# A change to a kernel

A Trainium2 kernel in Tile. Each change is traced through the code before it is run; then its result is given, and at the end why.

## The inputs

From the reference program:

~~~python
D_MODEL = 1024
BATCH = 1
SEQ = 1024
DEPTH = 1
DEC_BATCH = 8
DEC_SEQ = 8
PAST_LEN = 8192
PAGE_SIZE = 128
HEAD_DIM = 64
N_RET_HEADS = 8
RET_WIDTH = N_RET_HEADS * HEAD_DIM
N_SWA_HEADS = 8
N_SWA_KV = 2
SWA_GROUP = N_SWA_HEADS // N_SWA_KV
SWA_WIDTH = N_SWA_HEADS * HEAD_DIM
SWA_KV_WIDTH = N_SWA_KV * HEAD_DIM
MIX_WIDTH = RET_WIDTH + SWA_WIDTH
IN_WIDTH = 4 * RET_WIDTH + SWA_WIDTH + 2 * SWA_KV_WIDTH
D_FF = 4 * D_MODEL
WINDOW = 128
RET_CHUNK = 128
EPS = 1e-6
NEG_INF = -1e30
kernel_name = "hymba_retention_swa_sink_decode_step"
_drawn_inputs = setup_inputs
def setup_inputs(seed: int = 0) -> dict:
    key = jax.random.key(seed)
    ks = jax.random.split(key, 14)
    wb = min(WINDOW, PAST_LEN)
    f32 = jnp.float32
    return {
        "x_prompt": jax.random.normal(ks[0], (BATCH, SEQ, D_MODEL), f32),
        "x_sample": jax.random.normal(ks[1], (DEC_BATCH, DEC_SEQ, D_MODEL), f32),
        "state_ret": 0.5 * jax.random.normal(ks[2], (DEC_BATCH, N_RET_HEADS, HEAD_DIM, HEAD_DIM), f32),
        "cache_swa_k": jax.random.normal(ks[3], (DEC_BATCH, wb, N_SWA_KV, HEAD_DIM), f32),
        "cache_swa_v": jax.random.normal(ks[4], (DEC_BATCH, wb, N_SWA_KV, HEAD_DIM), f32),
        "norm_mix_gain": 1.0 + 0.02 * jax.random.normal(ks[5], (D_MODEL,), f32),
        "w_in": jax.random.normal(ks[6], (D_MODEL, IN_WIDTH), f32) * D_MODEL ** -0.5,
        "q_norm_gain": 1.0 + 0.02 * jax.random.normal(ks[7], (HEAD_DIM,), f32),
        "k_norm_gain": 1.0 + 0.02 * jax.random.normal(ks[8], (HEAD_DIM,), f32),
        "attn_sinks": jax.random.normal(ks[9], (N_SWA_HEADS,), f32),
        "w_out": jax.random.normal(ks[10], (MIX_WIDTH, D_MODEL), f32) * MIX_WIDTH ** -0.5,
        "norm_ffn_gain": 1.0 + 0.02 * jax.random.normal(ks[11], (D_MODEL,), f32),
        "w_up": jax.random.normal(ks[12], (D_MODEL, D_FF), f32) * D_MODEL ** -0.5,
        "w_down": jax.random.normal(ks[13], (D_FF, D_MODEL), f32) * D_FF ** -0.5,
    }
def setup_inputs(seed=0):
    import zlib
    import numpy as np
    out = dict(_drawn_inputs(seed))
    spreads = {}
    factors = {'q_norm_gain': 8.0, 'k_norm_gain': 2.961, 'norm_ffn_gain': 3.255, 'attn_sinks': 8.0}
    for name, (base, spread) in spreads.items():
        noise = np.random.default_rng([zlib.crc32(name.encode()), seed]).standard_normal(out[name].shape)
        drawn = base * np.exp(spread * noise) if base else spread * noise
        out[name] = __import__('jax').numpy.asarray(drawn.astype(out[name].dtype))
    for name, factor in factors.items():
        out[name] = (out[name] * factor).astype(out[name].dtype)
    return out
~~~

## The kernel

This version passes the check below. Parts that the changes do not touch are left out, as marked.

~~~python
from contextlib import ExitStack
from itertools import chain
import numpy as np
import concourse.bass as bass
import concourse.tile as tile
from concourse import mybir
from concourse._compat import with_exitstack
F32 = mybir.dt.float32
F32R = mybir.dt.float32r
AF = mybir.ActivationFunctionType
ALU = mybir.AluOpType
AX = mybir.AxisListType
PSUM = bass.MemoryType.PSUM
DRAM = bass.MemoryType.DRAM
TC_KW = {"schedule_with_timeline_sim": True}
P = 128
WARM = 18
T = 1088
NB = 8
Q = 272
CH = ((0, 384), (384, 384), (768, 320))
EPS = 1e-6
def tok_tile(t):
    off = 960 if t == 8 else t * 128
    c = min(off // 384, 2)
    return off, c, off - CH[c][0]
@with_exitstack
def hymba_layer(ctx: ExitStack, tc: tile.TileContext, a: dict, o: dict):
    nc = tc.nc
    const = ctx.enter_context(tc.tile_pool(name="const", bufs=1))
    front = ExitStack()
    slots = front.enter_context(tc.tile_pool(name="slots", bufs=1))
    proj = ExitStack()
    hn0x = ExitStack()
    hnp = {1: proj.enter_context(tc.tile_pool(name="hn1", bufs=1, side="right", reuse_waits="tile"))}
    ring = proj.enter_context(tc.tile_pool(name="ring", bufs=2, side="right", reuse_waits="tile"))
    hnp[2] = proj.enter_context(tc.tile_pool(name="hn2", bufs=1, side="right", reuse_waits="tile"))
    hnp[0] = hn0x.enter_context(tc.tile_pool(name="hn0", bufs=1, side="right", reuse_waits="tile"))
    scratch = ctx.enter_context(tc.tile_pool(name="scratch", bufs=1, space=DRAM))
    def slot(i, dt, name):
        return slots.tile([P, 3072], dt, tag=f"s{i}", name=name)
    def slot3(i, dt, name, cw):
        return slot(i, dt, name)[:, : 8 * cw].rearrange("p (k n) -> p k n", k=8)
    def hn_tile(x, c, cw):
        t_ = hnp[c].tile([P, 8 * cw], F32R, tag=f"hn{x}{c}", name=f"hn{x}{c}")
        return t_.rearrange("p (k n) -> p k n", k=8)
    def cload(name):
        t_ = const.tile(list(a[name].shape), F32, name="c_" + name)
        nc.sync.dma_start(t_, a[name])
        return t_
    def wload(src, kk, name, lo_eng="p", parts=2, after=()):
        hi = ring.tile([P, 2048], F32R, tag="whi", name=name + "_hi")
        lo = ring.tile([P, 2048], F32R, tag="wlo", name=name + "_lo")
        n = 2048 // parts
        after = list(after)
        for h in range(2):
            raw = ring.tile([P, 1024], F32, tag="raw", name=f"{name}_raw{h}", bufs=3)
# ... lines 58 to 68 left out
    ones = const.tile([P, 64], F32, name="ones")
    nc.vector.memset(ones, 1.0)
    warm = const.tile([P, 1], F32, name="warm")
# ... lines 72 to 74 left out
    def load_x(c, k, n):
        c0, cw = CH[c]
        nc.sync.dma_start(
            xs[c][:, k : k + n, :],
            a["xT"][:, 8 * c0 + k * cw : 8 * c0 + (k + n) * cw].rearrange("p (k n) -> p k n", k=n),
        )
# ... lines 81 to 90 left out
    mhalf = const.tile([P, 1], F32, name="mhalf")
    nc.vector.memset(mhalf, -0.5)
    nsinks = const.tile([P, 9], F32, name="nsinks")
    nc.vector.tensor_scalar_mul(nsinks, sinks, -1.0)
    qg8 = const.tile([P, 1], F32, name="qg8")
    nc.vector.tensor_scalar_mul(qg8, qkg[:, 0:1], 0.125)
    halves2 = const.tile([P, 2], F32, name="halves2")
# ... lines 98 to 101 left out
    nt = attn.enter_context(tc.tile_pool(name="nt", bufs=3))
    qr_d = scratch.tile([P, 4, T], F32, name="qr_d")
    kr_d = scratch.tile([P, 4, T], F32, name="kr_d")
    r_d = scratch.tile([T], F32, name="r_d")
    g_d = scratch.tile([P, 4, T], F32, name="g_d")
    ms_hi_d = scratch.tile([P, 4, T], F32, name="ms_hi_d")
    ms_lo_d = scratch.tile([P, 4, T], F32, name="ms_lo_d")
    y_d = scratch.tile([P, 4, 4, 2, Q], F32, name="y_d")
    wd_d = {f: scratch.tile([P, 2, 512], F32, name=f"wd_d{f}") for f in range(2, 6)}
    u_d = [scratch.tile([P, 2, 2, 7, Q], F32, name=f"u_d{g}") for g in range(8)]
    def rsqrt_inplace(ap, n):
        nc.gpsimd.tensor_tensor(ap, ap, mhalf.broadcast_to([P, n]), ALU.pow)
    def split_scaled(src, gain, hi, lo):
        nc.scalar.activation(hi, src, AF.Copy, scale=gain)
        nc.vector.scalar_tensor_tensor(lo, src, gain, hi.bitcast(F32), ALU.mult, ALU.subtract)
    def square_sum(acc, src, k, nm):
        cw = src.shape[-1]
        if k == 0:
            nc.scalar.activation(acc, src, AF.Square)
        else:
            sq = nt.tile([P, 512], F32, tag="ntmp", name=f"sq{nm}_{k}")
            nc.scalar.activation(sq[:, :cw], src, AF.Square)
            nc.vector.tensor_tensor(acc, acc, sq[:, :cw], ALU.add)
    def col_sums(out, src, rhs):
        for q in range(0, 128, 32):
            nc.tensor.matmul(out[q : q + 32], src[:, q : q + 32], rhs, start=True, stop=True)
    def inv_rms(acc, offs, rst, nm):
        n = len(offs)
        ps = psB.tile([P, 512], F32, tag="t2", name="psr" + nm)
        for i, r in enumerate(offs):
            col_sums(ps[:, i : i + 1], acc[:, r : r + 128], ones[:, 0:1])
        nc.vector.tensor_scalar(rst, ps[:, :n], 1.0 / 1024.0, EPS, ALU.mult, ALU.add)
        rsqrt_inplace(rst, n)
    def spread(rst, rsb):
        nc.sync.dma_start(r_d[0:1024].rearrange("(t p) -> p t", p=128), rst[:, :8])
        nc.sync.dma_start(r_d[1024:1088].rearrange("(p t) -> p t", t=1), rst[64:128, 8:9])
        nc.sync.dma_start(rsb, r_d.unsqueeze(0).broadcast_to([P, T]))
    OFFS = ((0, 128, 256), (0, 128, 256), (0, 128, 192))
    def mm3(ps, lh, ll, rh, rl, first, last, more=False):
        nc.tensor.matmul(ps, lh, rh, start=first, stop=False, skip_group_check=more)
        nc.tensor.matmul(ps, ll, rh, start=False, stop=False, skip_group_check=more)
        return nc.tensor.matmul(ps, lh, rl, start=False, stop=last, skip_group_check=more)
    psA = front.enter_context(tc.tile_pool(name="psA", bufs=3, space=PSUM))
    psB = front.enter_context(tc.tile_pool(name="psB", bufs=2, space=PSUM))
    wps = psB.tile([P, 512], F32, tag="t3", name="wps", bufs=1)
# ... lines 147 to 150 left out
    def bank(name):
        pool, tag, n = banks[turn[0] % 8]
        turn[0] += 1
        return pool.tile([P, 512], F32, tag=tag, bufs=n, name=name)
    hn = [tuple(hn_tile(x, c, CH[c][1]) for x in "hl") for c in (2, 1, 0)][::-1]
    rst = const.tile([P, 9], F32, name="rst")
    rsb = nt.tile([P, T], F32, tag="rsb", name="rsb", bufs=1)
    def squares_of(c):
        c0, cw = CH[c]
        for k in range(8):
            square_sum(rsb[:, c0 : c0 + cw], xs[c][:, k, :], k, f"m{c}")
# ... lines 162 to 167 left out
    def proj_tok(t, w, ps):
        _, c, r = tok_tile(t)
        hi, lo = hn[c]
        for k in range(8):
            lh, ll = hi[:, k, r : r + 128], lo[:, k, r : r + 128]
            mm3(ps[:, :256], lh, ll, w[0][:, k, :], w[1][:, k, :], k == 0, k == 7)
        return ps
    sp = attn.enter_context(tc.tile_pool(name="swa", bufs=2))
    def proj_feat(w, j, c, ps):
        cw = CH[c][1]
        for k in range(8):
            lh, ll = (w[i][:, k, j * 128 : j * 128 + 128] for i in range(2))
            mm3(ps[:, :cw], lh, ll, hn[c][0][:, k, :], hn[c][1][:, k, :], k == 0, k == 7)
        return ps
# ... lines 182 to 186 left out
    q8 = sp.tile([P, 8, 4, 8], F32, tag="q8", name="q8", bufs=1)
    nc.vector.memset(q8s, 0.0)
    slopes = sp.tile([P, 8], F32, tag="slopes", name="slopes", bufs=1)
    for h in range(8):
        nc.gpsimd.memset(slopes[:, h : h + 1], -(2.0 ** -(h + 1)))
    dtab = sp.tile([P, 256], F32, tag="dtab", name="dtab", bufs=1)
    nslope = sp.tile([P, 1], F32, tag="nslope", name="nslope", bufs=1)
    for d_, s_ in ((dtab, "dtab"), (nslope, "nslope")):
        nc.sync.dma_start(d_, a[s_])
    k8 = sp.tile([P, 192], F32, tag="k8", name="k8", bufs=1)
    v8 = sp.tile([64, 128], F32, tag="v8", name="v8", bufs=1)
    rq = sp.tile([P, 8, 2, 4], F32, tag="rq", name="rq", bufs=1)
    nsl = sp.tile([P, 8, 2, 4], F32, tag="nsl", name="nsl", bufs=1)
    def inv_rms_q(c):
        t_ = slice(3 * c, min(3 * c + 3, 8))
        n = t_.stop - t_.start
        rt8 = rst[:, t_].unsqueeze(2).broadcast_to([P, n, 8])
        rqf, nslf = (v[:, t_].rearrange("p t h j -> p t (h j)") for v in (rq, nsl))
        nc.vector.tensor_tensor(rqf, rqf, rt8, ALU.mult)
        nc.vector.tensor_tensor(rqf, rqf, rt8, ALU.mult)
        nc.vector.tensor_scalar(rqf, rqf, 1.0 / 64.0, EPS, ALU.mult, ALU.add)
        rsqrt_inplace(rq[:, t_].rearrange("p t h j -> p (t h j)"), 8 * n)
        nc.vector.tensor_tensor(rqf, rqf, rt8, ALU.mult)
        nc.vector.reciprocal(nslf, rqf)
        nc.vector.tensor_tensor(nslf, nslf, slopes.unsqueeze(1).broadcast_to([P, n, 8]), ALU.mult)
    def proj_q(blk, w):
        for c, (c0, cw) in enumerate(CH):
            for jj in range(2):
                j = 2 * blk + jj
                ps = proj_feat(w, jj, c, bank("psq"))
                sq = nt.tile([P, 512], F32, tag="ntmp", name="sqq")
# ... lines 218 to 231 left out
                pr = psB.tile([P, 512], F32, tag="t2", name="prq")
# ... lines 233 to 244 left out
    kl2 = [sl8[:, 2048:3072], sp.tile([P, 1024], F32R, tag="kl", name="kl", bufs=1)]
# ... lines 246 to 250 left out
    for t in range(9):
        off, c, r0 = tok_tile(t)
        rt = rst[:, t : t + 1]
        ps = proj_tok(t, w, psA.tile([P, 512], F32, tag="mm", name="pst"))
        sq = sp.tile([P, 128], F32, tag="hsq", name="hsq")
        nc.scalar.activation(sq, ps[:, :128], AF.Square, scale=rt)
        r = sp.tile([P, 2], F32, tag="hr", name="hr")
# ... lines 258 to 261 left out
        kn = sp.tile([P, 128], F32, tag="kn", name="kn")
# ... lines 263 to 266 left out
        pt = psB.tile([P, 512], F32, tag="t2", name="ptk")[:, :128]
# ... lines 268 to 288 left out
    def softmax(s, n, sk, nsk, nm, scale=None):
        mx = sp.tile([P, 4], F32, tag="mx", name="mx" + nm)
# ... lines 291 to 294 left out
        es = sp.tile([P, 4], F32, tag="es", name="es" + nm)
        nc.vector.tensor_tensor(es, sk, mx, ALU.add)
        ss = sp.tile([P, 4], F32, tag="ss", name="ss" + nm)
# ... lines 298 to 306 left out
    def transposed(s, j0, n, nm):
        pp = psB.tile([P, 512], F32, tag="t2", name="pp" + nm)
        for g in range(4):
            nc.tensor.transpose(pp[:n, g * 128 : g * 128 + 128], s[:, g, j0 : j0 + n], ident)
        return pp
    def mix_store(mh, ml, t0, n):
        for d_, m_ in ((ms_hi_d, mh), (ms_lo_d, ml)):
            nc.sync.dma_start(d_[:, :, t0 : t0 + n], m_[:, : 4 * n].bitcast(F32).rearrange("p (g n) -> p g n", g=4))
    def swa_block(c):
        pts = []
        mh = sp.tile([P, 512], F32R, tag="mh", name=f"mh{c}")
        ml = sp.tile([P, 512], F32R, tag="ml", name=f"ml{c}")
        k0 = max(c - 1, 0) * 128
        n = 128 if c == 0 else 256
        for kv in range(2):
# ... lines 322 to 324 left out
            qx = sp.tile([P, 4, 128], F32R, tag="qx", name="qx" + nm)
# ... lines 326 to 328 left out
            st = sp.tile([P, 4, 256], F32, tag="s", name="s" + nm, bufs=3)
            s = st[:, :, 256 - n :]
            for gg in range(2):
                ps = psB.tile([P, 512], F32, tag="t1", name="sc" + nm)
# ... lines 333 to 341 left out
            pt = sp.tile([P, 2, 512], F32, tag="pt", name="pt" + nm)
# ... lines 343 to 349 left out
        po = psB.tile([P, 512], F32, tag="t3", bufs=1, name=f"po{c}")
        first = None
# ... lines 352 to 370 left out
    pr = psB.tile([P, 512], F32, tag="t2", name="prq8")
# ... lines 372 to 374 left out
    rq8 = sp.tile([P, 8], F32, tag="rq8", name="rq8", bufs=1)
    nsl8 = sp.tile([P, 4], F32, tag="nsl8", name="nsl8", bufs=1)
# ... lines 377 to 393 left out
    s8 = sp.tile([P, 4, 256], F32, tag="s", name="s8", bufs=3)[:, :, :192]
    for tt in range(2):
        ps = psB.tile([P, 512], F32, tag="t1", name="sc8")
# ... lines 397 to 415 left out
    for h, n in ((0, 128), (1, 64)):
        pp = transposed(s8, h * 128, n, "s")
        pt = nt.tile([P, 512], F32, tag="ntmp", name=f"pt8{h}")
        nc.vector.tensor_copy(pt[:n], pp[:n])
        ptv.append(pt.rearrange("p (t b k r) -> p t b k r", t=4, b=2, k=2))
    po8 = psB.tile([P, 512], F32, tag="t3", bufs=1, name="po8")
# ... lines 422 to 429 left out
    mh = sp.tile([P, 512], F32R, tag="mh", name="mhs")
    ml = sp.tile([P, 512], F32R, tag="ml", name="mls")
# ... lines 432 to 436 left out
    for blk in range(4):
        w = wload(a["w_in"][3 + blk], 8, f"wqk{blk}")
        dst = qr_d if blk < 2 else kr_d
        for j in range(2):
            m = (blk % 2) * 2 + j
            for c, (c0, cw) in enumerate(CH):
                ps = proj_feat(w, j, c, psA.tile([P, 512], F32, tag="mm", name="psf"))
                st = sp.tile([P, 384], F32, tag="qkst", name="qkst")
                nc.vector.tensor_tensor(st[:, :cw], ps[:, :cw], rsb[:, c0 : c0 + cw], ALU.mult)
                nc.sync.dma_start(dst[:, m, c0 : c0 + cw], st[:, :cw])
    for blk in range(2):
        w = wload(a["w_in"][7 + blk], 8, f"wg{blk}")
        for j in range(2):
            for c, (c0, cw) in enumerate(CH):
                ps = proj_feat(w, j, c, psA.tile([P, 512], F32, tag="mm", name="psg"))
                st = sp.tile([P, 384], F32, tag="qkst", name="gst")[:, :cw]
# ... lines 453 to 457 left out
    rp = ret.enter_context(tc.tile_pool(name="ret", bufs=2, reuse_waits="tile"))
    for tag, n in (("gt", 4), ("osq", 1), ("kd", 1)):
        for i in range(n):
            rp.tile([P, 512], F32, tag=tag, name=f"{tag}_", bufs=n)
    last_load = [None]
    def ret_load(t, homes):
        off = tok_tile(t)[0]
        qt, kt = (
            pl.tile([P, 4, 128], F32, tag=n + "8" * (t == 8), name=f"{n}{t}", bufs=bufs)
            for n, (pl, bufs) in zip(("qt", "kt"), homes)
        )
        nc.sync.dma_start(qt, qr_d[:, :, off : off + 128])
        nc.sync.dma_start(kt, kr_d[:, :, off : off + 128])
        gt = rp.tile([P, 4, 128], F32, tag="gt", name=f"gt{t}", bufs=4)
        last_load[0] = nc.sync.dma_start(gt, g_d[:, :, off : off + 128])
        return qt, kt, gt
    loaded8 = ret_load(8, ((rp, 1), (rp, 1)))
    w_v = [wload(a["w_in"][9 + i], 4, f"wv{i}") for i in range(2)]
    decs = rp.tile([P, 48], F32, tag="decs", name="decs", bufs=1)
# ... lines 477 to 482 left out
    mixtok8 = rp.tile([P, 512], F32, tag="mixtok8", name="mixtok8", bufs=1)
    state = None
    states = [rp.tile([P, 4, 2, 64], F32, tag=f"state{i}", name=f"state{i}", bufs=1) for i in range(2)]
    for st_ in states:
        nc.gpsimd.memset(st_, 0.0)
    intra = rp.tile([P, 8, 128], F32, tag="intra", name="intra", bufs=1)
    qdec = rp.tile([P, 4, 128], F32, tag="qdec", name="qdec", bufs=1)
# ... lines 490 to 502 left out
    for i in range(3):
        rp.tile([P, 512], F32, tag="rpt", name="rpt_", bufs=3)
    rv = ret.enter_context(tc.tile_pool(name="retv", bufs=2, reuse_waits="tile"))
    for tag, n in (("vt", 5), ("mt", 2), ("qd", 1)):
        for i in range(n):
            rv.tile([P, 512], F32, tag=tag, name=f"{tag}_", bufs=n)
    vts = {}
    def value_block(t):
        vt = vts[t] = vt8 if t == 8 else rv.tile([P, 512], F32, tag="vt", name=f"vtr{t}", bufs=5)
        _, c, r = tok_tile(t)
        ps = psA.tile([P, 512], F32, tag="mm", name="pst")
        for k in range(8):
            lh, ll = (x[:, k, r : r + 128] for x in hn[c])
            ins = mm3(ps, lh, ll, w_v[k // 4][0][:, k % 4, :], w_v[k // 4][1][:, k % 4, :], k == 0, k == 7)
        nc.scalar.activation(vt, ps, AF.Copy, scale=rst[:, t : t + 1])
        return ins.ins
    def scaled_keys(kt, dec, nm, tag="kd"):
        pk = psB.tile([P, 512], F32, tag="t2", name="pk" + nm)
        for p_ in range(4):
            ins = nc.tensor.transpose(pk[:, p_ * 128 : p_ * 128 + 128], kt[:, p_, :], ident)
        kd = (rv if tag == "mt" else rp).tile([P, 512], F32, tag=tag, name="kd" + nm, bufs=1 + (tag == "mt"))
        nc.vector.tensor_tensor(
            kd.rearrange("p (h d) -> p h d", h=8), pk.rearrange("p (h d) -> p h d", h=8),
            dec.unsqueeze(2).broadcast_to([P, 8, 64]), ALU.mult,
        )
        return kd, ins
    def head_norm(po, mt, rr, nm):
        nr = rr.stop - rr.start
        sq = rp.tile([P, 512], F32, tag="osq", name="osq" + nm, bufs=1)
        nc.scalar.activation(sq[rr], po[rr], AF.Square)
        r = rp.tile([P, 8], F32, tag="orr", name="orr" + nm)
        nc.vector.tensor_reduce(r[rr], sq[rr].rearrange("p (h d) -> p h d", h=8), AX.X, ALU.add)
        nc.vector.tensor_scalar(r[rr], r[rr], 1.0 / 64.0, EPS, ALU.mult, ALU.add)
        nc.gpsimd.tensor_tensor(r[rr], r[rr], mhalf[rr].broadcast_to([nr, 8]), ALU.pow)
        nc.vector.tensor_tensor(
            mt[rr].rearrange("p (h d) -> p h d", h=8), po[rr].rearrange("p (h d) -> p h d", h=8),
            r[rr].unsqueeze(2).broadcast_to([nr, 8, 64]), ALU.mult,
        )
    def retention_decode():
# ... lines 542 to 544 left out
        for hh in range(2):
            ps = psB.tile([P, 512], F32, tag="t1", name="rsr8")
# ... lines 547 to 552 left out
            pt = rp.tile([P, 4, 128], F32, tag="rpt", name="rptr8", bufs=3)
# ... lines 554 to 567 left out
        po = psB.tile([P, 512], F32, tag="t3", bufs=1, name="ror8")
# ... lines 569 to 573 left out
        pc = psB.tile([P, 512], F32, tag="t2", name="pcr8")
# ... lines 575 to 593 left out
        for p_ in range(4):
            pu = psB.tile([P, 512], F32, tag="t2", name="pur8")
# ... lines 596 to 612 left out
    def retention_block(t):
# ... lines 614 to 624 left out
        for i in range(2):
            ps = psB.tile([P, 512], F32, tag="t1", name="rs" + nm)
# ... lines 627 to 629 left out
            pt = rp.tile([P, 4, 128], F32, tag="rpt", name="rpt" + nm, bufs=3)
# ... lines 631 to 635 left out
        po = psB.tile([P, 512], F32, tag="t3", bufs=1, name="ro" + nm)
# ... lines 637 to 642 left out
        if t:
            qd = rv.tile([P, 4, 128], F32, tag="qd", name="qd" + nm, bufs=1)
# ... lines 645 to 650 left out
        pu = psB.tile([P, 512], F32, tag="t2", name="pu" + nm)
# ... lines 652 to 673 left out
        mt = rv.tile([P, 512], F32, tag="mt", name="mt" + nm)
        head_norm(po, mt, slice(0, 128), nm)
        return mt, gt
    def mix_block(t, mt, gt):
        off, c, r0 = tok_tile(t)
        d0 = 64 if t == 8 else 0
        pm = psB.tile([P, 512], F32, tag="t2", name="pm")
# ... lines 681 to 694 left out
    def pool(name, bufs=1, side=None, space=None):
        kw = {"space": space} if space else {}
        return tc.tile_pool(name=name, bufs=bufs, side=side, reuse_waits="tile", **kw)
    def halve(hi, lo, src, lo_eng):
        nc.scalar.copy(hi, src)
        lo_eng.tensor_tensor(lo, src, hi.bitcast(F32), ALU.subtract)
    def wsplit(src, tag, name, lo_eng):
        w = (mid if tag == "wb" else mw).tile([P, 2, 512], F32R, tag=tag, name=name, bufs=4)
        halve(w[:, 0, :], w[:, 1, :], src, lo_eng)
        return w
    def rawload(src, name, tag="raw", pl=None):
        if tag == "rawb":
            t_ = ope.tile([P, 4, Q], F32, tag="op" + ("6h", "2h", "2l", "5h", "5l", "6l", "1h", "1l")[kept[0] % 8], name=name)
            raw = t_.rearrange("p k n -> p (k n)")[:, :1024]
            kept[0] += 1
        else:
            raw = mw.tile([P, 1024], F32, tag=tag, name=name, bufs=3)
        nc.scalar.dma_start(raw, src)
        return raw
    mix, acc, fs, last_out = {}, {}, {}, [None]
    def mix_load(s, pl):
        for x, d_ in zip("hl", (ms_hi_d, ms_lo_d)):
            t_ = mix[s, "a" + x] = pl.tile([P, 4, 2, Q], F32R, tag="mixa" + x, name=f"mixa{x}{s}")
            nc.sync.dma_start(
                t_.bitcast(F32).rearrange("p k h n -> p k (h n)"), d_[:, :, 2 * Q * s : 2 * Q * s + 2 * Q]
            )
    def wo_pair(s, m, half):
        raw = mw.tile([P, 1024], F32, tag="raw", name=f"wo{half}{s}_{m}_raw", bufs=3)
        c0 = 512 * (half == "a")
        nc.sync.dma_start(
            raw.rearrange("p (m n) -> p m n", m=2), a["w_out"][m : m + 2, :, c0 : c0 + 512].rearrange("m p n -> p m n")
        )
        for i in range(2):
            yield wsplit(raw[:, i * 512 : i * 512 + 512], "wa", f"wo{half}{s}_{m + i}", nc.vector)
    def out_half(s, half, ps, h, w, first, last):
        for k in range(4):
            lh, ll = (w[:, i, k * 128 : k * 128 + 128] for i in range(2))
            mh, ml = (mix[s, half + x][:, k, h, :] for x in "hl")
            last_out[0] = mm3(ps, lh, ll, mh, ml, first and k == 0, last and k == 3)
    def residual(s, m, pss):
        y = om.tile([P, 2, Q], F32, tag="y", name=f"y{s}_{m}", bufs=2)
# ... lines 736 to 740 left out
        if m > 5 and s == 0:
            f = mx0.tile([P, 2, Q], F32, tag=f"f{m}", name=f"f{s}_{m}")
        else:
            f = om.tile([P, 2, Q], F32, tag=f"f{min(m, 4)}", name=f"f{s}_{m}", bufs=1 + m // 4)
        fs[s, m] = f
        nc.scalar.activation(f, y, AF.Copy, scale=g_ffn[:, m : m + 1])
        def squares():
            if m == 0:
                acc[s] = mw.tile([P, 2, Q], F32, tag="acc", name=f"acc{s}")
                nc.scalar.activation(acc[s], y, AF.Square)
            else:
                sq = om.tile([P, 2, Q], F32, tag="sq", name=f"sq{s}_{m}")
                nc.scalar.activation(sq, y, AF.Square)
                nc.vector.tensor_tensor(acc[s], acc[s], sq, ALU.add)
        return squares
    def out_parts(s, ms, half, psum, pss):
        for m in ms:
            if m % 2 == 0:
                gen = wo_pair(s, m, half)
            w = next(gen)
            for h in range(2):
                if half == "a":
                    pss[m, h] = psum()
                out_half(s, half, pss[m, h], h, w, half == "a", half == "r")
# ... lines 765 to 767 left out
        def put(i, src):
            halve(ops[i][s][0][:, kk, :], ops[i][s][1][:, kk, :], src, nc.vector)
# ... lines 770 to 783 left out
    def norm(s):
        ps = psM.tile([P, 512], F32, tag="b", name=f"psr{s}")
        for h in range(2):
            for i, r in enumerate((0, 128, 144)):
                col_sums(ps[:, 3 * h + i : 3 * h + i + 1], acc[s][:, h, r : r + 128], ones[:, 0:1])
        rf = (rst, nsinks)[s][:, 0:6]
        nc.vector.tensor_scalar(rf, ps[:, :6], 1.0 / 1024.0, EPS, ALU.mult, ALU.add)
        rsqrt_inplace(rf, 6)
    def norm_spread(s, ins):
        rf = (rst, nsinks)[s][:, 0:6]
        for h in range(2):
            pb = psM.tile([P, 512], F32, tag="b", name=f"psn{s}{h}")
            for i, (c0, n) in enumerate(((0, 128), (128, 128), (256, 16))):
                with tc.issue_after(ins.ins):
                    nc.tensor.matmul(
                        pb[:, c0 : c0 + n], rf[:, 3 * h + i : 3 * h + i + 1].broadcast_to([P, 128]), ident[:, 128 - n :],
                        start=True, stop=True,
                    )
            nc.scalar.copy(rsf[:, s, h, :], pb[:, :Q])
    def queued(ins, f, *args):
        with tc.issue_after(ins):
            return f(*args)
# ... lines 806 to 816 left out
    def split_space(views):
        qbh, qbl, kk = views
        for v in (qbh, qbl):
            nc.scalar.activation(
                v.rearrange("p (r n) -> p r n", r=2),
                qdec.rearrange("p q n -> p (q n)").unsqueeze(1).broadcast_to([P, 2, 512]), AF.Copy, scale=0.0,
            )
        qbh, qbl = (v.rearrange("p (q h n) -> p q h n", q=4, h=2) for v in (qbh, qbl))
        kh, kl = (kk[:, i : i + 512].rearrange("p (q n) -> p q n", q=4) for i in (0, 512))
        return qbh, qbl, kh, kl
    qbh, qbl, kh, kl = split_space([ring.tile([P, 1024], F32R, tag="raw", name=f"qk{i}", bufs=3) for i in range(3)])
    for i, x in enumerate("hl"):
        mix[0, "r" + x] = slot(6 + i, F32R, "mixr" + x)[:, : 8 * Q].rearrange("p (k h n) -> p k h n", k=4, h=2)
    held, mxr, mxrx = {}, None, ExitStack()
# ... lines 831 to 846 left out
        held[t] = retention_block(t)
# ... lines 848 to 850 left out
    mw = ctx.enter_context(pool("mw", side="right"))
    rsf = mw.tile([P, 2, 2, Q], F32, tag="rsf", name="rsf")
    ox = ExitStack()
    om = ox.enter_context(pool("o", side="right"))
    for x in "hl":
        mix[1, "r" + x] = om.tile([P, 4, 2, Q], F32R, tag="mixr" + x, name="mixr1" + x)
# ... lines 857 to 859 left out
    early = lambda: psA.tile([P, 512], F32, tag="mm", name="pso")[:, :Q]
# ... lines 861 to 890 left out
    PROD = (1, 2, 6, 5, 7, 4, 3)
    B11, B21, B22, T1, T2, T3, T4 = range(7)
    RIGHT = {1: B11, 2: B21, 3: B22, 4: T4, 5: T1, 6: T2, 7: T3}
    psM = ctx.enter_context(pool("psM", 8, space=PSUM))
    def bank(name):
        return psM.tile([P, 512], F32, tag="b", name=name)[:, :Q]
    opx = ExitStack()
    ops = [[None, None] for _ in range(7)]
    ope = ctx.enter_context(pool("ope", side="left"))
    kept = [0]
    def operand_tiles(s):
        opp = opx.enter_context(pool(f"ops{s}", side="left"))
        for n, i in enumerate(PROD):
            ops[RIGHT[i]][s] = [
                (ope if s == 0 and n < 4 else opp).tile([P, 4, Q], F32R, tag=f"op{i}{x}", name=f"op{RIGHT[i]}_{s}{x}")
                for x in "hl"
            ]
    def left(order, src, name, lo_eng, raw_tag="raw", raw_pool=None, s_tag="S", s_pool=None, tags=("wa", "wb"), raws=None, sums=None, stored=None):
# ... lines 909 to 913 left out
        def comb(i, p_, q_, op):
            t_ = have[i] = (s_pool or mid).tile([P, 512], F32, tag=s_tag, name=f"{name}_s{i}", bufs=10 if s_tag == "Sb" else 4)
            last_comb[name, i] = nc.gpsimd.tensor_tensor(t_, p_, q_, op).ins
        for n, i in enumerate(order):
# ... lines 918 to 922 left out
            if i == 3:
                comb(3, a12, have[6], ALU.subtract)
            if i == 1 and stored is not None:
                w = (mid if tags[0] == "wb" else mw).tile([P, 2, 512], F32R, tag=tags[0], name=f"{name}_w1", bufs=4)
                nc.sync.dma_start(w.bitcast(F32), stored)
                yield w
                continue
            yield wsplit(have[i], tags[n % len(tags)], f"{name}_w{i}", lo_eng)
    last_comb = {}
    late = lambda: bank("pso")
    operand_tiles(0)
# ... lines 934 to 941 left out
    for ms in ((0, 1), (2, 3), (4, 5), (6, 7)):
# ... lines 943 to 945 left out
        if ms == (6, 7):
            r0 = [rawload(a["w_up"][0][:, i * 1024 : i * 1024 + 1024], f"wu0_r{i + 1}") for i in range(2)]
            s56 = mw.tile([P, 1024], F32, tag="raw", name="wu0_s56", bufs=3)
            nc.gpsimd.tensor_tensor(s56[:, :512], r0[1][:, :512], r0[1][:, 512:], ALU.add)
            nc.gpsimd.tensor_tensor(s56[:, 512:], s56[:, :512], r0[0][:, :512], ALU.subtract)
            gen0 = left(
                PROD, None, "wu0", nc.vector, tags=("wa", "wa", "wa", "wa", "wb", "wb", "wb"), raws=r0,
# ... lines 953 to 963 left out
    mid = ctx.enter_context(pool("w", side="right"))
    ux = ExitStack()
    um = ux.enter_context(pool("u", side="right"))
    last_sub, last_store, last_sq = {}, [None], [None]
    L2 = 4
    l2 = opx.enter_context(pool("l2", side="left"))
    quarter = {(kh, s): [t_[:, 2 * kh : 2 * kh + 2, :] for t_ in ops[B21][s]] for kh in range(2) for s in range(2)}
    tcomb = {i: [l2.tile([P, 2, Q], F32R, tag=f"x{i}{x}", name=f"x{i}{x}") for x in "hl"] for i in (2, 3, 4)}
    tcomb[1] = quarter[0, 1]
    RIGHT2 = {1: quarter[0, 0], 2: quarter[1, 0], 3: quarter[1, 1], 4: tcomb[4], 5: tcomb[1], 6: tcomb[2], 7: tcomb[3]}
    tp2 = {}
    def prepare():
        def split(i, k, src):
            with tc.issue_after(last_copy[0]):
                nc.scalar.copy(tcomb[i][0][:, k, :], src)
            nc.vector.tensor_tensor(tcomb[i][1][:, k, :], src, tcomb[i][0][:, k, :].bitcast(F32), ALU.subtract)
        def join(eng, behind, b, k, home=None):
            t_ = um.tile([P, Q], F32, tag="t2", name=f"e{k}", bufs=4) if home is None else home
            with tc.issue_after(behind):
                eng.tensor_tensor(t_, b[0][:, k, :].bitcast(F32), b[1][:, k, :].bitcast(F32), ALU.add)
            return t_
        first = []
        for k in range(2):
            home = None if k else pre.tile([P, 2, 256], F32, tag="pw", name="e12_0").rearrange("p a n -> p (a n)")[:, :Q]
            behind = last_comb["wu2", 7] if k else last_sub[1, 1]
            e22 = join(nc.vector, last_stt[0], quarter[1, 1], k)
            e21 = join(nc.gpsimd, behind, quarter[1, 0], k)
            e11 = join(nc.gpsimd, behind, quarter[0, 0], k)
            e12 = join(nc.vector, last_stt[0], quarter[0, 1], k, home)
            nc.vector.tensor_tensor(e22, e22, e12, ALU.subtract)
            nc.vector.tensor_tensor(e12, e12, e11, ALU.subtract)
            nc.vector.tensor_tensor(e11, e22, e11, ALU.add)
            nc.vector.tensor_tensor(e21, e21, e11, ALU.subtract)
            first.append(e12)
            yield
            split(3, k, e22)
            yield
            split(2, k, e11)
            yield
            split(4, k, e21)
            yield
        for k in range(2):
            split(1, k, first[k])
        yield
    def left2(fp, tags):
        raw = mid.tile([P, 1024], F32, tag="rawp", name=f"wp{fp}_r")
        nc.scalar.dma_start(
            raw.rearrange("p (f n) -> p f n", f=2), a["w_up"][fp : fp + 2, :, 512:1024].rearrange("f p n -> p f n")
        )
        a11, a12, a21, a22 = (raw[:, 256 * i : 256 * i + 256] for i in range(4))
        yield wsplit(raw[:, :512], tags[0], f"wp{fp}_a", nc.vector)
        s23, s14 = (mid.tile([P, 512], F32, tag="S", name=f"wp{fp}_s{i}", bufs=4) for i in (2, 1))
        s2, s3, s1, s4 = s23[:, :256], s23[:, 256:], s14[:, :256], s14[:, 256:]
        nc.gpsimd.tensor_tensor(s1, a21, a22, ALU.add)
        nc.gpsimd.tensor_tensor(s2, s1, a11, ALU.subtract)
        nc.gpsimd.tensor_tensor(s3, a11, a21, ALU.subtract)
        yield wsplit(s23, tags[1], f"wp{fp}_s23", nc.vector)
        w = (mid if tags[2] == "wb" else mw).tile([P, 2, 512], F32R, tag=tags[2], name=f"wp{fp}_d", bufs=4)
        halve(w[:, 0, :256], w[:, 1, :256], a22, nc.vector)
        yield w
        nc.gpsimd.tensor_tensor(s4, a12, s2, ALU.subtract)
        yield wsplit(s14, tags[3], f"wp{fp}_s14", nc.vector)
    def second(fp, tags):
        weights, banks, got = left2(fp, tags), {}, []
# ... lines 1028 to 1030 left out
        def product(i):
            n, c0, name = use[i]
            if n == len(got):
                got.append(next(weights))
            first = name not in banks
            if first:
                banks[name] = bank(f"ps2{name}")
            bk = banks[name]
            for k in range(2):
                lh, ll = (got[n][:, j, c0 + k * 128 : c0 + k * 128 + 128] for j in range(2))
                rh, rl = (v[:, k, :] for v in RIGHT2[i])
                mm3(bk, lh, ll, rh, rl, first and k == 0, k == 1, not first)
            f_, s = copies[i] if i in copies else sums[i]
            if i in copies:
                t_ = tp2[fp + f_, s] = um.tile([P, Q], F32, tag="t2", name=f"t2{fp + f_}_{s}", bufs=4)
# ... lines 1046 to 1050 left out
    def up(fp):
        trail = fp >= L2 - 1 and fp % 2 == 1 and fp < 15
        prods = PROD if fp < L2 else (1, 6, 5, 7, 4, 3) if fp == 15 else (1, 5, 6, 7, 4, 3)
        tags, tags2 = ("wa", "wb"), ("wb", "wb", "wa", "wa")
        if fp < L2 - 1:
            tags = ("wa", "wa", "wb", "wb")
        elif trail and fp < L2:
            tags, tags2 = ("wa", "wb", "wb", "wb", "wa", "wa", "wa"), ("wa", "wa", "wb", "wb")
        elif trail:
            tags = ("wa", "wa", "wa", "wb", "wb", "wb")
        gen = chain(ready, gen0) if fp == 0 else left(prods, a["w_up"][fp], f"wu{fp}", nc.vector, tags=tags)
        two = second(fp + 1, tags2) if trail else None
        x, y, z = ([bank(f"ps{n}{s}") if n != "y" or fp < L2 else None for s in range(2)] for n in "xyz")
        home = {1: (x, True), 2: (y, True), 6: (x, False), 5: (z, True), 7: (x, False), 4: (x, False), 3: (z, False)}
        ra, rb = ([um.tile([P, n, Q], F32, tag=f"r{n}{s}", name=f"r{n}t{fp}_{s}") for s in range(2)] for n in (2, 4))
        b1 = um.tile([P, 2, Q], F32, tag="b1", name=f"b1{fp}") if fp % 2 == 0 else mw.tile([P, 2, Q], F32, tag="acc", name=f"b1{fp}")
        held, wait, ws = {}, [], {}
# ... lines 1068 to 1074 left out
        def tq(n, s):
            return um.tile([P, Q], F32, tag="tq", name=f"{n}{fp}_{s}", bufs=6)
        def add(n, s, bank_):
            t_ = held[n, s]
            nc.vector.tensor_tensor(t_, t_, bank_, ALU.add)
            return t_
        def act(t_, src, s, h, dst):
            last_stt[0] = nc.vector.scalar_tensor_tensor(t_, src, 0.0, rsf[:, s, h, :], ALU.max, ALU.mult).ins
            return nc.scalar.activation(dst, t_, AF.Square)
        for i, s in order:
# ... lines 1085 to 1087 left out
            if i not in ws:
                behind = last_sub[0, 0] if (fp, i) in ((1, 3), (2, 6)) else None
                with tc.issue_after(behind) if behind else ExitStack():
                    ws[i] = next(gen)
            w = ws[i]
            bk, first = home[i][0][s], home[i][1]
            for k in range(4):
                lh, ll = (w[:, j, k * 128 : k * 128 + 128] for j in range(2))
                rh, rl = (ops[RIGHT[i]][s][j][:, k, :] for j in range(2))
                mm = mm3(bk, lh, ll, rh, rl, first and k == 0, k == 3, not first)
            if i == 1 and fp >= L2:
                t_ = tp2[fp, s]
                nc.vector.tensor_tensor(t_, t_, bk, ALU.add)
                act(t_, t_, s, 0, b1[:, s, :])
            elif i in (1, 6, 7):
                t_ = held[i, s] = tq(f"m{i}", s) if i > 1 else um.tile([P, Q], F32, tag="t2", name=f"m1{fp}_{s}", bufs=4)
                last_copy[0] = nc.scalar.copy(t_, bk).ins
            if i == 2:
                t_ = add(1, s, bk)
                wait.append((t_, t_, s, 0, b1[:, s, :]))
                if fp or s == 0:
                    act(*wait.pop())
            if fp == 2 and (i, s) in ((2, 1), (6, 0), (6, 1), (5, 0), (7, 1), (4, 0), (4, 1), (3, 1)) or (fp, i, s) == (3, 2, 1):
                next(ready2)
            if fp == 0 and (i, s) == (5, 0):
                norm(1)
            if fp == 0 and (i, s) == (5, 1):
                norm_spread(1, mm)
            if i == 7:
# ... lines 1117 to 1120 left out
            if i == 4:
                squared = act(tq("v", s), bk, s, 0, ra[s][:, 0, :])
                last_sq[0] = squared.ins
                nc.sync.dma_start(u_d[fp // 2][:, fp % 2, s, 1:3, :], ra[s])
                if s:
                    nc.sync.dma_start(u_d[fp // 2][:, fp % 2, :, 0, :], b1)
            if fp == 15 and s == 1 and i == 1:
                first_down(1, ("1h", "1l", "2h", "2l"))()
            if fp == 15 and s == 1 and i == 5:
                split6.append(first_down(6, ("6h", "6l", "5h", "5l")))
            if i == 3:
                t_ = add(6, s, bk)
                if fp == 15 and s:
                    with tc.issue_after(squared.ins):
                        split6[0]()
                b11, b21, b22 = b1[:, s, :], ra[s][:, 0, :], ra[s][:, 1, :]
                t1, t2, t3, t4 = (rb[s][:, i_, :] for i_ in range(4))
                r12 = t3
                act(t_, t_, s, 1, r12)
                eng = nc.vector if fp in (0, 15) and s else nc.gpsimd
                sub = lambda o_, p_, q_: eng.tensor_tensor(o_, p_, q_, ALU.subtract)
                sub(t1, r12, b11)
                sub(t2, b22, t1)
                last_sub[fp, s] = sub(t4, b21, t2).ins
                sub(t3, b22, r12)
                last_store[0] = nc.sync.dma_start(u_d[fp // 2][:, fp % 2, s, 3:, :], rb[s]).ins
    begun, raws1, sums1 = {}, [], {}
    def first_down(j, tags):
        u_raw, raw, u_hi, u_lo = (
            ope.tile([P, 4, Q], dt, tag="op" + tag, name=f"{n}0_{j}")
# ... lines 1151 to 1153 left out
        nc.scalar.dma_start(u_raw, u_d[0][:, :, :, RIGHT[j], :])
        raw = raw.rearrange("p k n -> p (k n)")[:, :1024]
        h = len(raws1) * 1024
        nc.scalar.dma_start(raw, a["w_down"][1][:, h : h + 1024])
        raws1.append(raw)
        begun[j] = u_hi, u_lo
        if j == 6:
            t_ = ope.tile([P, 4, Q], F32, tag="op1h", name="wd1_s56").rearrange("p k n -> p (k n)")
# ... lines 1162 to 1166 left out
    pre = opx.enter_context(pool("pre", side="left"))
    def split_down(f, c):
        w = pre.tile([P, 2, 256], F32R, tag="pw", name=f"pw{f}_{c}")
        with tc.issue_after(last_store[0]):
            nc.sync.dma_start(w[:, 1, :].bitcast(F32), a["w_down"][f][:, c : c + 256])
        yield
        with tc.issue_after(last_sq[0]):
            nc.scalar.copy(w[:, 0, :], w[:, 1, :].bitcast(F32))
        nc.vector.tensor_tensor(w[:, 1, :], w[:, 1, :].bitcast(F32), w[:, 0, :].bitcast(F32), ALU.subtract)
        nc.sync.dma_start(wd_d[f][:, :, c : c + 256], w.bitcast(F32))
        yield
    last_stt, last_copy, ready2 = [None], [None], prepare()
    pieces = chain(*(split_down(f, c) for f in range(2, 6) for c in (0, 256)))
    for fp in range(16):
# ... lines 1181 to 1186 left out
    DOWN = (1, 6, 7, 4, 5, 3, 2)
    INTO = {1: 0, 6: 1, 7: 3, 4: 2, 5: 3, 3: 1, 2: 0}
    accs, done, copied, added = {}, set(), {}, {}
    def act_tiles(g, i):
        ur = dn.tile([P, 4, 2, Q], F32, tag="ur", name=f"ur{g}_{i}", bufs=2)
        return ur, [dn.tile([P, 4, 2, Q], F32R, tag=f"u{x}", name=f"u{x}{g}_{i}", bufs=2) for x in "hl"]
    def half_tiles(t_, h):
        return t_[0][:, 2 * h : 2 * h + 2], [v[:, 2 * h : 2 * h + 2] for v in t_[1]]
# ... lines 1195 to 1198 left out
    accs[0] = dn.tile([P, 4, 2, Q], F32, tag="a0", name="a0")
    for g, (f0, nf) in enumerate(((0, 2), (2, 4), (6, 4), (10, 4), (14, 2))):
# ... lines 1201 to 1208 left out
        for i in DOWN:
# ... lines 1210 to 1235 left out
            if q_ not in accs:
                accs[q_] = dn.tile([P, 4, 2, Q], F32, tag=f"a{q_}", name=f"a{q_}")
# ... lines 1238 to 1256 left out
            if 0 <= n < 16:
                yt = dn.tile([P, 2, Q], F32, tag="yt", name=f"yt{n}", bufs=2)
# ... lines 1259 to 1262 left out
def _tables():
# ... lines 1264 to 1276 left out
    qdecS = np.tile(qdecP[:, :, 0:8], (1, 1, 8))
    decs = np.zeros((128, 48), f)
    decs[:, 0:8] = np.exp(lg[None, :] * (f(127.0) - i[:, None])).astype(f) * f(0.125)
    decs[64:, 8:16] = np.tile(np.exp(lg[None, :] * (f(7.0) - i[:8, None])).astype(f) * f(0.125), (8, 1))
# ... lines 1281 to 1308 left out
_OUTS = {
# ... lines 1310 to 1312 left out
def _layout(inp):
    f = {k: np.asarray(v) for k, v in inp.items()}
    ar = dict(_tables())
    xa = np.concatenate([f["x_prompt"][0], f["x_sample"].reshape(64, 1024)], axis=0)
    ar["xT"] = np.concatenate(
        [xa[c0 : c0 + cw].reshape(cw, 8, 128).transpose(2, 1, 0).reshape(128, 8 * cw) for c0, cw in CH], axis=1
    )
    ar["xY"] = xa.reshape(2, 544, 8, 128).transpose(3, 0, 2, 1)
    def quads(w):
        k, m = w.shape
        w = w.reshape(2, k // 256, 128, 2, m // 2).transpose(2, 3, 0, 1, 4)
        return w.reshape(128, 2 * k * m // 256)
    def kblocks(w, cols):
        return np.stack([w[:, cc].reshape(8, 128, 256).transpose(1, 0, 2).reshape(128, 2048) for cc in cols])
    r = np.arange
    qs_cols = 2048 + np.concatenate([np.concatenate([r(64) + j * 64, r(64) + (j + 4) * 64]) for j in range(4)])
    cols = [qs_cols[:256], qs_cols[256:], r(256) + 2560]
    cols += [r(256) + 256 * i for i in (0, 1, 2, 3, 6, 7)]
    w_v = f["w_in"][:, 1024:1536].reshape(2, 4, 128, 512).transpose(0, 2, 1, 3).reshape(2, 128, 2048)
    ar["w_in"] = np.concatenate([kblocks(f["w_in"], cols), w_v])
    rows = np.concatenate([r(512)] + [512 + r(64) + h * 64 for j in range(4) for h in (j, j + 4)])
    ar["w_out"] = f["w_out"][rows].reshape(8, 128, 8, 128).transpose(2, 1, 0, 3).reshape(8, 128, 1024)
    ar["w_up"] = np.stack([quads(f["w_up"][:, 256 * i : 256 * i + 256]) for i in range(16)])
    ar["w_down"] = np.stack([quads(f["w_down"][256 * i : 256 * i + 256]) for i in range(16)])
    ar["g_mix"] = f["norm_mix_gain"].reshape(8, 128).T
    ar["g_ffn"] = f["norm_ffn_gain"].reshape(8, 128).T
    ar["qkg"] = np.stack([np.tile(f["q_norm_gain"], 2), np.tile(f["k_norm_gain"], 2)], axis=1)
    sk = f["attn_sinks"]
    ar["sinks"] = np.concatenate([np.tile(sk[None], (128, 1)), np.tile(np.repeat(sk, 8), 2)[:, None]], axis=1)
    ar["kc"] = f["cache_swa_k"].reshape(8, 128, 128).transpose(2, 0, 1)
    ar["vc"] = f["cache_swa_v"].reshape(8, 128, 128).transpose(1, 0, 2)
    ar["s0"] = f["state_ret"].reshape(8, 4, 2, 64, 64).transpose(2, 3, 1, 0, 4).reshape(128, 4, 8, 64)
    return {k: np.ascontiguousarray(v) for k, v in ar.items()}
def _unlayout(r):
    y = r["yT"].reshape(128, 2, 2, 4, 2, Q).transpose(4, 2, 5, 1, 3, 0).reshape(T, 1024)
    st = r["st"].reshape(2, 64, 4, 64).transpose(2, 0, 1, 3).reshape(1, 8, 64, 64)
    kp = r["kp"].T.reshape(1, 128, 2, 64)
    vp = r["vp"].reshape(1, 128, 2, 64)
    s0 = r["s0"].reshape(2, 64, 4, 8, 64).transpose(3, 2, 0, 1, 4).reshape(8, 8, 64, 64)
    kc = r["kc"].transpose(1, 2, 0).reshape(8, 128, 2, 64)
    vc = np.concatenate([r["vc"].transpose(1, 0, 2), r["vc_new"].reshape(8, 8, 128)], axis=1).reshape(8, 128, 2, 64)
    outs = (y[:1024].reshape(1, 1024, 1024), y[1024:].reshape(8, 8, 1024), st, kp, vp, s0, kc, vc)
    return tuple(np.ascontiguousarray(v) for v in outs)
def kernel(**inputs):
    import concourse.bacc as _bacc
    from concourse.bass_utils import run_bass_kernel_spmd as _run
    arrays = _layout(inputs)
    nc = _bacc.Bacc("TRN2", target_bir_lowering=False, num_devices=1, dynamic_dma_scratch_size=1024)
    a = {k: nc.dram_tensor("in_" + k, v.shape, F32, kind="ExternalInput").ap() for k, v in arrays.items()}
    o = {k: nc.dram_tensor("out_" + k, s, F32, kind="ExternalOutput").ap() for k, s in _OUTS.items()}
    with tile.TileContext(nc, **TC_KW) as tc:
        hymba_layer(tc, a, o)
    r = _run(nc, [{"in_" + k: v for k, v in arrays.items()}], core_ids=[0])
    return _unlayout({k: np.asarray(r.results[0]["out_" + k]) for k in _OUTS})
~~~

## The check

Each version is built for the chip and then run in the instruction-level simulator with its race detector on. The run must end, and the outputs must be finite and agree with the reference within bounds. A version can fail by a data race, a semaphore race, a deadlock, NaN or inf, wrong values, a read of memory that it has not written, or a refusal by the build. The simulator fills memory that was never written with NaN and refuses most reads of bytes that still belong to an earlier tile. Tile gives a tile its slot at its first write; tiles of one tag take their slots in the order in which the code first writes them, while other ready work may be reordered; a deadlock over slots is found when the kernel is built.

## Change 1, to the kernel above

~~~diff
--- before.py
+++ after.py
@@ -974,7 +974,7 @@
     tp2 = {}
     def prepare():
         def split(i, k, src):
-            with tc.issue_after(last_copy[0]):
+            with tc.issue_after(last_sq[0] if i == 3 and k else last_copy[0]):
                 nc.scalar.copy(tcomb[i][0][:, k, :], src)
             nc.vector.tensor_tensor(tcomb[i][1][:, k, :], src, tcomb[i][0][:, k, :].bitcast(F32), ALU.subtract)
         def join(eng, behind, b, k, home=None):
@@ -982,34 +982,40 @@
             with tc.issue_after(behind):
                 eng.tensor_tensor(t_, b[0][:, k, :].bitcast(F32), b[1][:, k, :].bitcast(F32), ALU.add)
             return t_
-        first = []
+        home = pre.tile([P, 2, Q], F32, tag="pw", name="e12")
+        e22 = join(nc.vector, last_stt[0], quarter[1, 1], 0)
+        e21 = join(nc.gpsimd, last_sub[1, 1], quarter[1, 0], 0)
+        e11 = join(nc.gpsimd, last_sub[1, 1], quarter[0, 0], 0)
+        e12 = join(nc.vector, last_stt[0], quarter[0, 1], 0, home[:, 0, :])
+        first = [e12]
         for k in range(2):
-            home = None if k else pre.tile([P, 2, 256], F32, tag="pw", name="e12_0").rearrange("p a n -> p (a n)")[:, :Q]
-            behind = last_comb["wu2", 7] if k else last_sub[1, 1]
-            e22 = join(nc.vector, last_stt[0], quarter[1, 1], k)
-            e21 = join(nc.gpsimd, behind, quarter[1, 0], k)
-            e11 = join(nc.gpsimd, behind, quarter[0, 0], k)
-            e12 = join(nc.vector, last_stt[0], quarter[0, 1], k, home)
-            nc.vector.tensor_tensor(e22, e22, e12, ALU.subtract)
-            nc.vector.tensor_tensor(e12, e12, e11, ALU.subtract)
-            nc.vector.tensor_tensor(e11, e22, e11, ALU.add)
-            nc.vector.tensor_tensor(e21, e21, e11, ALU.subtract)
-            first.append(e12)
+            eng = nc.gpsimd if k else nc.vector
+            if k:
+                e22, e21, e11 = (join(eng, last_comb["wu2", 7], quarter[q_], 1) for q_ in ((1, 1), (1, 0), (0, 0)))
+                e12 = join(eng, last_comb["wu2", 7], quarter[0, 1], 1, home[:, 1, :])
+                first.append(e12)
+                yield
+            with tc.issue_after(last_comb["wu2", 3]) if k else ExitStack():
+                eng.tensor_tensor(e22, e22, e12, ALU.subtract)
+                eng.tensor_tensor(e12, e12, e11, ALU.subtract)
+                eng.tensor_tensor(e11, e22, e11, ALU.add)
+                eng.tensor_tensor(e21, e21, e11, ALU.subtract)
             yield
             split(3, k, e22)
             yield
+            split(4, k, e21)
+            yield
             split(2, k, e11)
-            yield
-            split(4, k, e21)
             yield
         for k in range(2):
             split(1, k, first[k])
         yield
     def left2(fp, tags):
         raw = mid.tile([P, 1024], F32, tag="rawp", name=f"wp{fp}_r")
-        nc.scalar.dma_start(
-            raw.rearrange("p (f n) -> p f n", f=2), a["w_up"][fp : fp + 2, :, 512:1024].rearrange("f p n -> p f n")
-        )
+        with tc.issue_after(last_sq[0]):
+            nc.scalar.dma_start(
+                raw.rearrange("p (f n) -> p f n", f=2), a["w_up"][fp : fp + 2, :, 512:1024].rearrange("f p n -> p f n")
+            )
         a11, a12, a21, a22 = (raw[:, 256 * i : 256 * i + 256] for i in range(4))
         yield wsplit(raw[:, :512], tags[0], f"wp{fp}_a", nc.vector)
         s23, s14 = (mid.tile([P, 512], F32, tag="S", name=f"wp{fp}_s{i}", bufs=4) for i in (2, 1))
@@ -1107,7 +1113,7 @@
                 wait.append((t_, t_, s, 0, b1[:, s, :]))
                 if fp or s == 0:
                     act(*wait.pop())
-            if fp == 2 and (i, s) in ((2, 1), (6, 0), (6, 1), (5, 0), (7, 1), (4, 0), (4, 1), (3, 1)) or (fp, i, s) == (3, 2, 1):
+            if fp == 2 and (i, s) in ((2, 1), (6, 0), (6, 1), (5, 0), (7, 1), (3, 0), (3, 1)) or fp == 3 and (i, s) in ((1, 0), (1, 1), (2, 1)):
                 next(ready2)
             if fp == 0 and (i, s) == (5, 0):
                 norm(1)
@@ -1357,7 +1363,7 @@
     import concourse.bacc as _bacc
     from concourse.bass_utils import run_bass_kernel_spmd as _run
     arrays = _layout(inputs)
-    nc = _bacc.Bacc("TRN2", target_bir_lowering=False, num_devices=1, dynamic_dma_scratch_size=1024)
+    nc = _bacc.Bacc("TRN2", target_bir_lowering=False, num_devices=1, dynamic_dma_scratch_size=512)
     a = {k: nc.dram_tensor("in_" + k, v.shape, F32, kind="ExternalInput").ap() for k, v in arrays.items()}
     o = {k: nc.dram_tensor("out_" + k, s, F32, kind="ExternalOutput").ap() for k, s in _OUTS.items()}
     with tile.TileContext(nc, **TC_KW) as tc:
~~~

### Trace

1. Hunks in order.
   - `split`: for `i == 3 and k`, the scalar copy queues behind `last_sq[0]` instead of `last_copy[0]`. It touches `tcomb[3]`, k=1.
   - `prepare`: `home` becomes one `[P, 2, 272]` F32 tile of tag `pw`. Both halves hold an `e12`, so k=1's `e12` leaves tag `t2`. All k=1 joins and combinations move to gpsimd, split over two yields, and the split order becomes 3, 4, 2.
   - `left2`: the `rawp` load on the scalar queue goes behind `last_sq[0]`.
   - `up`: the trigger set for `next(ready2)` changes.
   - `kernel`: `dynamic_dma_scratch_size` goes from 1024 to 512.

2. Does the number of `next(ready2)` calls match the yields? Resumptions are counted by hand.
   - First: four k=0 joins and k=0 combinations.
   - Second, third, fourth: `split(3,0)`, `split(4,0)`, `split(2,0)`.
   - Fifth: k=1 joins. Sixth: k=1 combinations.
   - Seventh, eighth, ninth: `split(3,1)`, `split(4,1)`, `split(2,1)`.
   - Tenth: both `split(1, …)`, ending at the last yield.

   Triggers at fp 2 are (2,1), (6,0), (6,1), (5,0), (7,1), (3,0), (3,1), seven in all. At fp 3 they are (1,0), (1,1), (2,1), three more. Ten meets ten, so there is no `StopIteration` and nothing is left unrun. `order` is built in left-out lines; `PROD = (1, 2, 6, 5, 7, 4, 3)` puts 3 last, and the mapping assumes that order.

3. Is the arithmetic unchanged? For both k: `e22 -= e12`, `e12 -= e11`, `e11 = e22 + e11`, `e21 -= e11`, in the former sequence. The generator expression unpacks `(1,1)`, `(1,0)`, `(0,0)` into `e22, e21, e11`, matching the former `quarter[1, 1]`, `quarter[1, 0]`, `quarter[0, 0]`. `first.append(e12)` now comes before the subtraction, but it stores the same view of `home[:, 1, :]`, which is modified in place. `split(1, 1, first[1])` runs four resumptions later and Tile tracks the read after that write. Splits 4 and 2 read different tiles (`e21`, `e11`), and neither is altered after the combinations, so exchanging them changes no value.

4. Does the overwrite of `quarter[0, 1]` still come after all its readers? `tcomb[1] = quarter[0, 1]` is half of `ops[B21][1]`. Its readers are the joins at fp 2 (k=0 reads row 0, k=1 row 1) and product 2 for s=1 at fp 0 to 3. `split(1, …)` fires at fp 3 (2,1), and the `next` stands below the matmul loop, so those matmuls are already traced. Tile then makes the copies wait for the matmul reads. This place is as before.

5. Are the other combined operands complete before `second(4, …)` reads them? `x4` row 1 is written at fp 3 (1,0) and `x2` row 1 at (1,1), later than before. The call site of `product` and its `use` table are left out. `tcomb[1]` was complete only at fp 3 (2,1) already. The fp 3 tag sequence lists seven tags for the first-level weights and four for the second, which suggests the second-level products follow. A use of `x4` before (1,0) would need a second-level product ahead of the first product of its own round; no printed line shows one.

6. Do the `t2` slots (4) suffice, given the new edges? First-write order is m1 2_0, m1 2_1, e22_0, e21_0, e11_0, e22_1, e21_1, e11_1, m1 3_0, m1 3_1, then the tiles of `second`.
   - At (7,1) the k=0 tiles have been read by `split(3,0)`, `split(4,0)` and `split(2,0)`, all traced earlier, so three slots are available.
   - At fp 3 (1,0), m1 3_0 takes the fourth slot. `split(4,1)` is then queued behind that copy through `last_copy[0]`, and e21_1 is released only by that split. A cycle would need m1 3_0 to wait for e21_1; it does not.
   - At (1,1), m1 3_1 needs a slot while e21_1, e11_1 and m1 3_0 may be live. e22_1 is freed by `split(3,1)`, traced at fp 2 (3,1) behind a fp 2 square. Its slot serves, so `split(2,1)` behind m1 3_1 also proceeds.

   The peak is exactly four, with `e12_1` in `home`. No circular wait forms.

7. Does the longer use of `pw` (one slot) block `split_down`? Formerly `e12_0` held the slot from fp 2 (2,1) to `split(1, 0)` at fp 3 (2,1). Now `home` holds it over the same interval, with `split(1, 1)` traced immediately after. A `split_down` piece that wants the slot meets the same pair of bounds. Neither final split depends on a piece: its edges are `last_copy[0]`, its source and the earlier readers of the rows it overwrites. Every byte read from `home` is in a row already written by its join.

8. Do the dictionary keys and anchors exist? `last_comb["wu2", 7]` was already looked up at the fifth resumption, at (7,1). `last_comb["wu2", 3]` is looked up at the sixth, fp 2 (3,0). `ws[3]` is fetched before that product's matmuls, and reaching that yield runs `comb(3, a12, have[6], ALU.subtract)`, which stores the key. The lookup is guarded by `if k`. `last_sq[0]` has been set since the fp 0 product 4. Its instruction is a scalar activation, so the edge applies to the scalar copy and to the scalar-queue DMA alike. Each anchor is an instruction traced earlier.

9. Can gpsimd order close a loop? The k=1 joins follow comb 7, and the k=1 combinations follow comb 3. Comb 3 needs an `S` slot, freed by an earlier weight split, which needs a weight slot freed by earlier matmuls. None of those reads a k=1 value. The eight new gpsimd instructions touch only SBUF (`ops`, `t2`, `home`), as required since GpSimd cannot access PSUM. Inputs and outputs cover the same 128 partitions; the Trainium skill's page on the GPSIMD engine says a core keeps its own 16 partitions, so no core reads what another wrote. The `bitcast(F32)` reads match the former gpsimd joins.

10. Is the delayed `rawp` load dangerous? Its readers (`wsplit`, the gpsimd sums, `halve`) depend on the DMA's completion through Tile. The anchor is the latest product 4 square already traced, so its own needs precede the load. Later weight tiles may start later, which costs time only.

11. Does space hold? The `pw` slot grows from 2·256·4 = 2048 to 2·272·4 = 2176 bytes, that is 128 bytes, a multiple of 32. The DMA scratch setting falls by 512. The total cannot be formed from the printed lines, but if the setting counts bytes per partition the net is 384 bytes freed. The scratch serves software descriptor generation for gpsimd DMAs. All printed `dma_start` calls are on sync or scalar, whose path the Trainium skill's DMA page describes as having no SBUF ring. Whether a left-out line issues a gpsimd DMA, or whether the builder has a floor above 512, cannot be read here; that stays the residual risk.

12. Weighing: counts, values, keys, slots and edges all close. The riskiest new access is the m1 3_1 write into `t2` while e21_1 and e11_1 are live. It is closed by `split(3, k, e22)` being traced at fp 2 (3,1) behind the older `last_sq[0]`, together with `e12` living in `home[:, 1, :]`. The smaller doubts are the scratch size and the unseen product order. The forecast is that the version passes.

Verdict before the run: it passes the check (chance of passing: 86 in 100).

### Result

The version passed the check.

## Why change 1 passed

A near version deadlocked:

~~~text
DeadlockException: Deadlock detected!
Tile rw0_1_10045 (needed by I-10049, InstDMACopy from kernel.py::1162) is waiting for a slot of tag 'op1l' of pool 'ope' (bufs=1); all of that tag's slots are held by op0_0l_5099.
Tile rw0_6_10115 (needed by I-10119, InstDMACopy from kernel.py::1162) is waiting for a slot of tag 'op6l' of pool 'ope' (bufs=1); all of that tag's slots are held by op4_0l_5103.
Tile ur0_1_10044 (needed by I-10048, InstDMACopy from kernel.py::1159) is waiting for a slot of tag 'op1h' of pool 'ope' (bufs=1); all of that tag's slots are held by op0_0h_5098.
[cut]
~~~

From that version to this one (the hunks that bear on the fault; 2 others are left out):

~~~diff
--- before.py
+++ after.py
@@ -975,5 +975,5 @@
     def prepare():
         def split(i, k, src):
-            with tc.issue_after(last_copy[0]):
+            with tc.issue_after(last_sq[0] if i == 3 and k else last_copy[0]):
                 nc.scalar.copy(tcomb[i][0][:, k, :], src)
             nc.vector.tensor_tensor(tcomb[i][1][:, k, :], src, tcomb[i][0][:, k, :].bitcast(F32), ALU.subtract)
@@ -983,14 +983,15 @@
                 eng.tensor_tensor(t_, b[0][:, k, :].bitcast(F32), b[1][:, k, :].bitcast(F32), ALU.add)
             return t_
-        home = pre.tile([P, 2, 256], F32, tag="pw", name="e12_0").rearrange("p a n -> p (a n)")[:, :Q]
+        home = pre.tile([P, 2, Q], F32, tag="pw", name="e12")
         e22 = join(nc.vector, last_stt[0], quarter[1, 1], 0)
         e21 = join(nc.gpsimd, last_sub[1, 1], quarter[1, 0], 0)
         e11 = join(nc.gpsimd, last_sub[1, 1], quarter[0, 0], 0)
-        e12 = join(nc.vector, last_stt[0], quarter[0, 1], 0, home)
+        e12 = join(nc.vector, last_stt[0], quarter[0, 1], 0, home[:, 0, :])
         first = [e12]
         for k in range(2):
             eng = nc.gpsimd if k else nc.vector
             if k:
-                e22, e21, e11, e12 = (join(eng, last_comb["wu2", 7], quarter[q_], 1) for q_ in ((1, 1), (1, 0), (0, 0), (0, 1)))
+                e22, e21, e11 = (join(eng, last_comb["wu2", 7], quarter[q_], 1) for q_ in ((1, 1), (1, 0), (0, 0)))
+                e12 = join(eng, last_comb["wu2", 7], quarter[0, 1], 1, home[:, 1, :])
                 first.append(e12)
                 yield
@@ -1113,5 +1114,5 @@
                 if fp or s == 0:
                     act(*wait.pop())
-            if fp == 2 and (i, s) in ((2, 1), (6, 0), (6, 1), (5, 0), (7, 1), (3, 0)) or fp == 3 and (i, s) in ((1, 0), (1, 1), (2, 0), (2, 1)):
+            if fp == 2 and (i, s) in ((2, 1), (6, 0), (6, 1), (5, 0), (7, 1), (3, 0), (3, 1)) or fp == 3 and (i, s) in ((1, 0), (1, 1), (2, 1)):
                 next(ready2)
             if fp == 0 and (i, s) == (5, 0):
~~~

The weak place is tag `t2`, `bufs=4`, at fp 3. In the near version all four k=1 joins (e22, e21, e11, e12) took `t2` slots, and none was released before fp 3. Its `split(3, 1)` ran at (1, 0), after `last_copy[0] = nc.scalar.copy(t_, bk).ins` for m1 3_0. That copy needs a `t2` slot. The first release, e22's, comes from a split queued behind that same copy, and the later splits are queued behind it or a later copy. This is a closed cycle.

The passing version puts e12 in `home[:, 1, :]`, so three joins hold `t2` and m1 3_0 takes the fourth slot. It also runs `split(3, 1)` at fp 2 (3, 1) behind `last_sq[0]`, an fp 2 square, which frees e22's slot for m1 3_1. By the printed lines either measure alone seems to break the cycle; not run.

The message's printed part names `op1l`, `op6l` and `op1h` of `ope`, wanted by `first_down` while the `ops` operands still hold them. Those are likely downstream of the stall, since fp 3 never finishes; the `t2` pair is not in the uncut text. The rule comes from the code and the stated slot behaviour: a slot's release must not be queued behind the write that waits for it.

On a chip. No chip run of this version is shown, and a pass in the simulator leaves that open.

The trace in hindsight. Step 6 decided it: it counted three k=1 joins plus m1 3_0 in four `t2` slots and saw e22 released early; step 12 named the same place.

Step 9 is false in "The eight new gpsimd instructions". The k=1 joins of e21 and e11 already ran on `nc.gpsimd`, so six are new there: two joins and four combinations. Step 1 makes the same slip in "All k=1 joins and combinations move to gpsimd": only the joins of e22 and e12 and the four combinations move.

Steps 2, 5 and 9 rested partly on the unseen `order`, `product` and `left` lines. Step 7 leaned on the unseen driver of `pieces`, and step 11 could not form the space total. The pass settles for this check that the product order, the `pw` hold and a scratch size of 512 are accepted.

To carry over. When tiles of a small shared tag are prepared earlier or released later, count the live slots at each following first write of that tag, and check that no needed release is queued by `tc.issue_after` behind that same write.
